# Conditioning (ada) projections moved to column-tiled fp32 matmuls, with later ada weight blocks fed straight from the raw ring

A Trainium2 kernel in Tile, reviewed for correctness before it was run.

## The reference

~~~python
import math
import jax
import jax.numpy as jnp
from jax import lax
import numpy as np
D_MODEL = 1024
BATCH = 1
SEQ = 512
DEPTH = 2
CTX_LEN = 256
GRID_W = 64
CONV_W = 4
EPS = 1e-6
LRU_WIDTH = D_MODEL
LRU_BLOCKS = 8
LRU_BW = LRU_WIDTH // LRU_BLOCKS
LRU_C = 8.0
GLA_HEADS = 4
GLA_DK = D_MODEL // 2
GLA_DV = D_MODEL
GLA_DKH = GLA_DK // GLA_HEADS
GLA_DVH = GLA_DV // GLA_HEADS
GLA_RANK = 16
GLA_TAU = 16.0
GLA_CHUNK = 64
SSD_INNER = 2 * D_MODEL
SSD_HEADDIM = 64
SSD_HEADS = SSD_INNER // SSD_HEADDIM
SSD_STATE = 128
SSD_GROUPS = 4
SSD_HPG = SSD_HEADS // SSD_GROUPS
SSD_XBC = SSD_INNER + 2 * SSD_GROUPS * SSD_STATE
SSD_CHUNK = 64
N_BRANCH = 3
IN_WIDTHS = (LRU_WIDTH, LRU_WIDTH, GLA_DK, GLA_DK, GLA_DV, GLA_DV, 2 * GLA_RANK,
             SSD_INNER, SSD_XBC, 2 * SSD_HEADS, N_BRANCH * D_MODEL)
IN_TOTAL = sum(IN_WIDTHS)
kernel_name = 'hybrid_lru_gla_ssd_prefix_dit'
def _split_cols(u):
    parts = []
    start = 0
    for w in IN_WIDTHS:
        parts.append(u[..., start:start + w])
        start += w
    return parts
def _rmsnorm(x, g):
    xf = x.astype(jnp.float32)
    y = xf * lax.rsqrt(jnp.mean(xf * xf, axis=-1, keepdims=True) + EPS)
    return (y * g.astype(jnp.float32)).astype(x.dtype)
def _to_col_major(h, rows):
    b, length, dm = h.shape
    return h.reshape(b, rows, GRID_W, dm).transpose(0, 2, 1, 3).reshape(b, length, dm)
def _from_col_major(h, rows):
    b, length, dm = h.shape
    return h.reshape(b, GRID_W, rows, dm).transpose(0, 2, 1, 3).reshape(b, length, dm)
def _dwconv(u, w, b, line_len):
    bn, length, ch = u.shape
    ul = u.reshape(bn, length // line_len, line_len, ch)
    left = (CONV_W - 1) // 2
    up = jnp.pad(ul, ((0, 0), (0, 0), (left, CONV_W - 1 - left), (0, 0)))
    out = b + w[0] * up[:, :, 0:line_len]
    for k in range(1, CONV_W):
        out = out + w[k] * up[:, :, k:k + line_len]
    return out.reshape(bn, length, ch)
def _flip(ts):
    return tuple(jnp.flip(t, axis=1) for t in ts)
def _bidir(step, ctx_f, lat_f, ctx_b, lat_b, s0, need_ctx):
    yc_f, sc_f = step(*ctx_f, s0)
    yl_f, _ = step(*lat_f, sc_f)
    yc_b, sc_b = step(*_flip(ctx_b), s0)
    yl_b, _ = step(*_flip(lat_b), sc_b)
    y_lat = yl_f + jnp.flip(yl_b, axis=1)
    y_ctx = yc_f + jnp.flip(yc_b, axis=1) if need_ctx else None
    return y_ctx, y_lat
def _to_chunks(t, chunk):
    b, length = t.shape[:2]
    return jnp.moveaxis(t.reshape((b, length // chunk, chunk) + t.shape[2:]), 1, 0)
def _from_chunks(t):
    n, b, chunk = t.shape[:3]
    return jnp.moveaxis(t, 0, 1).reshape((b, n * chunk) + t.shape[3:])
def _lru_gates(xa, wr, br, wi, bi, lam):
    bn, length, width = xa.shape
    xb = xa.reshape(bn, length, LRU_BLOCKS, LRU_BW)
    r = jax.nn.sigmoid(jnp.einsum('blnk,nkj->blnj', xb, wr).reshape(bn, length, width) + br)
    i = jax.nn.sigmoid(jnp.einsum('blnk,nkj->blnj', xb, wi).reshape(bn, length, width) + bi)
    log_a = (-LRU_C * jax.nn.softplus(-lam) * r).astype(jnp.float32)
    a = jnp.exp(log_a)
    b = jnp.sqrt(-jnp.expm1(2.0 * log_a)) * (i * xa).astype(jnp.float32)
    return a, b
def _lru_scan(a, b, h0):
    def combine(lhs, rhs):
        return lhs[0] * rhs[0], rhs[0] * lhs[1] + rhs[1]
    a_cum, h = lax.associative_scan(combine, (a, b), axis=1)
    h = h + a_cum * h0[:, None]
    return h, h[:, -1]
def _gla_chunked(q, k, v, logg, s0):
    mask = jnp.tril(jnp.ones((GLA_CHUNK, GLA_CHUNK), dtype=bool))
    def body(state, xs):
        qc, kc, vc, gc = xs
        bc = jnp.cumsum(gc, axis=1)
        btot = bc[:, -1]
        qe = qc * jnp.exp(bc)
        ke = kc * jnp.exp(-bc)
        att = jnp.where(mask, jnp.einsum('bthk,bshk->bhts', qe, ke), 0.0)
        o = jnp.einsum('bhts,bshv->bthv', att, vc) + jnp.einsum('bthk,bhkv->bthv', qe, state)
        kd = kc * jnp.exp(btot[:, None] - bc)
        state = state * jnp.exp(btot)[..., None] + jnp.einsum('bshk,bshv->bhkv', kd, vc)
        return state, o
    xs = tuple(_to_chunks(t, GLA_CHUNK) for t in (q, k, v, logg))
    state, o = lax.scan(body, s0, xs)
    return _from_chunks(o), state
def _gla_inputs(s, p):
    bn, length = s[2].shape[:2]
    q = (s[2] * GLA_DKH ** -0.5).reshape(bn, length, GLA_HEADS, GLA_DKH)
    k = s[3].reshape(bn, length, GLA_HEADS, GLA_DKH)
    v = s[4].reshape(bn, length, GLA_HEADS, GLA_DVH)
    low = s[6].reshape(bn, length, 2, GLA_RANK)
    dirs = []
    for d in range(2):
        z = jnp.einsum('blr,rk->blk', low[:, :, d], p['gla_alpha_up'][d]) + p['gla_alpha_b'][d]
        logg = jax.nn.log_sigmoid(z.astype(jnp.float32)) / GLA_TAU
        dirs.append((q, k, v, logg.reshape(bn, length, GLA_HEADS, GLA_DKH)))
    return dirs[0], dirs[1]
def _ssd_chunked(xdt, adt, bm, cm, s0):
    idx = jnp.arange(SSD_CHUNK)
    mask = (idx[:, None] >= idx[None, :])[None, :, :, None, None]
    def body(state, xs):
        xc, ac, bc, cc = xs
        cum = jnp.cumsum(ac, axis=1)
        seg = cum[:, :, None] - cum[:, None, :]
        lmat = jnp.exp(jnp.where(mask, seg, -jnp.inf))
        cb = jnp.einsum('btgn,bsgn->btsg', cc, bc)
        y = jnp.einsum('btsgh,bsghp->btghp', cb[..., None] * lmat, xc)
        y = y + jnp.einsum('btgn,bghnp->btghp', cc, state) * jnp.exp(cum)[..., None]
        dec = jnp.exp(cum[:, -1:] - cum)
        state = state * jnp.exp(cum[:, -1])[..., None, None] + jnp.einsum('bsgn,bsghp->bghnp', bc, xc * dec[..., None])
        return state, y
    xs = tuple(_to_chunks(t, SSD_CHUNK) for t in (xdt, adt, bm, cm))
    state, y = lax.scan(body, s0, xs)
    return _from_chunks(y), state
def _ssd_inputs(s, line_len, p):
    bn, length = s[8].shape[:2]
    xbc = jax.nn.silu(_dwconv(s[8], p['conv_c_w'], p['conv_c_b'], line_len))
    gn = SSD_GROUPS * SSD_STATE
    xs = xbc[..., :SSD_INNER].reshape(bn, length, SSD_GROUPS, SSD_HPG, SSD_HEADDIM)
    bm = xbc[..., SSD_INNER:SSD_INNER + gn].reshape(bn, length, SSD_GROUPS, SSD_STATE)
    cm = xbc[..., SSD_INNER + gn:].reshape(bn, length, SSD_GROUPS, SSD_STATE)
    dt_raw = s[9].reshape(bn, length, 2, SSD_HEADS).astype(jnp.float32)
    dirs = []
    for d in range(2):
        dt = jax.nn.softplus(dt_raw[:, :, d] + p['ssd_dt_bias'][d]).reshape(bn, length, SSD_GROUPS, SSD_HPG)
        a = -jnp.exp(p['ssd_a_log'][d].astype(jnp.float32)).reshape(SSD_GROUPS, SSD_HPG)
        dirs.append((xs * dt[..., None], dt * a, bm, cm))
    return xs, dirs[0], dirs[1]
def _finish(s, ya, yb, yc, xs, p):
    bn, length = s[1].shape[:2]
    pa = (ya * jax.nn.silu(s[1])) @ p['w_pa']
    ob = _rmsnorm(yb, p['gla_norm_g']).reshape(bn, length, GLA_DV) * jax.nn.silu(s[5])
    pb = ob @ p['w_pb']
    yc = (yc + p['ssd_d'].reshape(SSD_GROUPS, SSD_HPG, 1) * xs).reshape(bn, length, SSD_INNER)
    gsz = SSD_INNER // SSD_GROUPS
    oc = _rmsnorm((yc * jax.nn.silu(s[7])).reshape(bn, length, SSD_GROUPS, gsz),
                  p['ssd_norm_g'].reshape(SSD_GROUPS, gsz))
    pc = oc.reshape(bn, length, SSD_INNER) @ p['w_pc']
    g = jax.nn.sigmoid(s[10]).reshape(bn, length, N_BRANCH, D_MODEL)
    merged = g[:, :, 0] * pa + g[:, :, 1] * pb + g[:, :, 2] * pc
    return merged @ p['w_out']
def _mixer(h_ctx, h_lat, line_len, need_ctx, p):
    f32 = jnp.float32
    s_c = _split_cols(h_ctx @ p['w_in'])
    s_l = _split_cols(h_lat @ p['w_in'])
    bn = h_lat.shape[0]
    lc = h_ctx.shape[1]
    def lru_in(s, line):
        xa = _dwconv(s[0], p['conv_a_w'], p['conv_a_b'], line)
        return [_lru_gates(xa, p['lru_wr'][d], p['lru_br'][d], p['lru_wi'][d], p['lru_bi'][d], p['lru_lam'][d])
                for d in range(2)]
    a_c = lru_in(s_c, lc)
    a_l = lru_in(s_l, line_len)
    ya_c, ya_l = _bidir(_lru_scan, a_c[0], a_l[0], a_c[1], a_l[1],
                        jnp.zeros((bn, LRU_WIDTH), f32), need_ctx)
    bf_c, bb_c = _gla_inputs(s_c, p)
    bf_l, bb_l = _gla_inputs(s_l, p)
    yb_c, yb_l = _bidir(_gla_chunked, bf_c, bf_l, bb_c, bb_l,
                        jnp.zeros((bn, GLA_HEADS, GLA_DKH, GLA_DVH), f32), need_ctx)
    xs_c, cf_c, cb_c = _ssd_inputs(s_c, lc, p)
    xs_l, cf_l, cb_l = _ssd_inputs(s_l, line_len, p)
    yc_c, yc_l = _bidir(_ssd_chunked, cf_c, cf_l, cb_c, cb_l,
                        jnp.zeros((bn, SSD_GROUPS, SSD_HPG, SSD_STATE, SSD_HEADDIM), f32), need_ctx)
    out_lat = _finish(s_l, ya_l, yb_l, yc_l, xs_l, p)
    out_ctx = _finish(s_c, ya_c, yb_c, yc_c, xs_c, p) if need_ctx else None
    return out_ctx, out_lat
def setup_inputs(seed: int = 0) -> dict:
    key = jax.random.key(seed)
    ks = jax.random.split(key, 32)
    f32 = jnp.float32
    def nrm(k, shape, scale):
        return jax.random.normal(k, shape, f32) * scale
    L = DEPTH
    a0 = jax.random.uniform(ks[20], (L, 2, LRU_WIDTH), f32, 0.9, 0.999)
    p_a = a0 ** (1.0 / LRU_C)
    lru_lam = jnp.log(p_a) - jnp.log1p(-p_a)
    a_init = jax.random.uniform(ks[21], (L, 2, SSD_HEADS), f32, 1.0, 16.0)
    dt0 = jnp.exp(jax.random.uniform(ks[22], (L, 2, SSD_HEADS), f32, math.log(1e-3), math.log(1e-1)))
    return {
        'x': nrm(ks[0], (BATCH, SEQ, D_MODEL), 1.0),
        'c': nrm(ks[1], (BATCH, D_MODEL), 1.0),
        'ctx': nrm(ks[2], (BATCH, CTX_LEN, D_MODEL), 1.0),
        'c_ctx': nrm(ks[3], (D_MODEL,), 1.0),
        'ada_w': nrm(ks[4], (L, D_MODEL, 3 * D_MODEL), 0.5 * D_MODEL ** -0.5),
        'ada_b': nrm(ks[5], (L, 3 * D_MODEL), 0.01),
        'pre_g': 1.0 + nrm(ks[6], (L, D_MODEL), 0.05),
        'post_g': 1.0 + nrm(ks[7], (L, D_MODEL), 0.05),
        'w_in': nrm(ks[8], (L, D_MODEL, IN_TOTAL), D_MODEL ** -0.5),
        'conv_a_w': nrm(ks[9], (L, CONV_W, LRU_WIDTH), CONV_W ** -0.5),
        'conv_a_b': nrm(ks[10], (L, LRU_WIDTH), 0.01),
        'lru_wr': nrm(ks[11], (L, 2, LRU_BLOCKS, LRU_BW, LRU_BW), LRU_BW ** -0.5),
        'lru_br': nrm(ks[12], (L, 2, LRU_WIDTH), 0.01),
        'lru_wi': nrm(ks[13], (L, 2, LRU_BLOCKS, LRU_BW, LRU_BW), LRU_BW ** -0.5),
        'lru_bi': nrm(ks[14], (L, 2, LRU_WIDTH), 0.01),
        'lru_lam': lru_lam,
        'gla_alpha_up': nrm(ks[15], (L, 2, GLA_RANK, GLA_DK), GLA_RANK ** -0.5),
        'gla_alpha_b': nrm(ks[16], (L, 2, GLA_DK), 0.1),
        'gla_norm_g': 1.0 + nrm(ks[17], (L, GLA_DVH), 0.05),
        'conv_c_w': nrm(ks[18], (L, CONV_W, SSD_XBC), CONV_W ** -0.5),
        'conv_c_b': nrm(ks[19], (L, SSD_XBC), 0.01),
        'ssd_a_log': jnp.log(a_init),
        'ssd_dt_bias': dt0 + jnp.log(-jnp.expm1(-dt0)),
        'ssd_d': 1.0 + nrm(ks[23], (L, SSD_HEADS), 0.05),
        'ssd_norm_g': 1.0 + nrm(ks[24], (L, SSD_INNER), 0.05),
        'w_pa': nrm(ks[25], (L, LRU_WIDTH, D_MODEL), LRU_WIDTH ** -0.5),
        'w_pb': nrm(ks[26], (L, GLA_DV, D_MODEL), GLA_DV ** -0.5),
        'w_pc': nrm(ks[27], (L, SSD_INNER, D_MODEL), SSD_INNER ** -0.5),
        'w_out': nrm(ks[28], (L, D_MODEL, D_MODEL), D_MODEL ** -0.5),
    }
def reference(x, c, ctx, c_ctx, ada_w, ada_b, pre_g, post_g, w_in, conv_a_w, conv_a_b,
              lru_wr, lru_br, lru_wi, lru_bi, lru_lam, gla_alpha_up, gla_alpha_b, gla_norm_g,
              conv_c_w, conv_c_b, ssd_a_log, ssd_dt_bias, ssd_d, ssd_norm_g,
              w_pa, w_pb, w_pc, w_out):
    rows = x.shape[1] // GRID_W
    x_lat, x_ctx = x, ctx
    for l in range(DEPTH):
        p = {
            'w_in': w_in[l], 'conv_a_w': conv_a_w[l], 'conv_a_b': conv_a_b[l],
            'lru_wr': lru_wr[l], 'lru_br': lru_br[l], 'lru_wi': lru_wi[l], 'lru_bi': lru_bi[l],
            'lru_lam': lru_lam[l], 'gla_alpha_up': gla_alpha_up[l], 'gla_alpha_b': gla_alpha_b[l],
            'gla_norm_g': gla_norm_g[l], 'conv_c_w': conv_c_w[l], 'conv_c_b': conv_c_b[l],
            'ssd_a_log': ssd_a_log[l], 'ssd_dt_bias': ssd_dt_bias[l], 'ssd_d': ssd_d[l],
            'ssd_norm_g': ssd_norm_g[l], 'w_pa': w_pa[l], 'w_pb': w_pb[l], 'w_pc': w_pc[l],
            'w_out': w_out[l],
        }
        col_major = (l % 2 == 1)
        need_ctx = l < DEPTH - 1
        line_len = rows if col_major else GRID_W
        shift, scale, gate = jnp.split(jax.nn.silu(c) @ ada_w[l] + ada_b[l], 3, axis=-1)
        shift_c, scale_c, gate_c = jnp.split(jax.nn.silu(c_ctx) @ ada_w[l] + ada_b[l], 3, axis=-1)
        h_lat = _rmsnorm(x_lat, pre_g[l]) * (1.0 + scale[:, None]) + shift[:, None]
        h_ctx = _rmsnorm(x_ctx, pre_g[l]) * (1.0 + scale_c) + shift_c
        if col_major:
            h_lat = _to_col_major(h_lat, rows)
        o_ctx, o_lat = _mixer(h_ctx, h_lat, line_len, need_ctx, p)
        if col_major:
            o_lat = _from_col_major(o_lat, rows)
        x_lat = x_lat + gate[:, None] * _rmsnorm(o_lat, post_g[l])
        if need_ctx:
            x_ctx = x_ctx + gate_c * _rmsnorm(o_ctx, post_g[l])
    return x_lat
_drawn_inputs = setup_inputs
def setup_inputs(seed=0):
    import zlib
    import numpy as np
    out = dict(_drawn_inputs(seed))
    spreads = {}
    factors = {'ada_b': 2.895,
     'post_g': 2.804,
     'conv_a_b': 4.53,
     'lru_br': 64.0,
     'lru_bi': 64.0,
     'gla_alpha_b': 8.0,
     'gla_norm_g': 8.0,
     'conv_c_b': 8.0,
     'ssd_d': 8.0,
     'ssd_norm_g': 6.012}
    for name, (base, spread) in spreads.items():
        noise = np.random.default_rng([zlib.crc32(name.encode()), seed]).standard_normal(out[name].shape)
        drawn = base * np.exp(spread * noise) if base else spread * noise
        out[name] = jnp.asarray(drawn.astype(out[name].dtype))
    for name, factor in factors.items():
        out[name] = (out[name] * factor).astype(out[name].dtype)
    return out
~~~

## The kernel before

This version passed the check below.

Parts that the change does not touch are left out, as marked.

~~~python
from contextlib import ExitStack
import concourse.bass as bass
import concourse.tile as tile
from concourse import mybir
from concourse.masks import make_identity
from concourse._compat import with_exitstack
F32 = mybir.dt.float32
F32R = mybir.dt.float32r
I32 = mybir.dt.int32
AF = mybir.ActivationFunctionType
ALU = mybir.AluOpType
AX = mybir.AxisListType
PSUM = bass.MemoryType.PSUM
P = 128
D = 1024
KT = D // P
TC = 256
TL = 512
T = TC + TL
NCH = T // P
ROWS = 8
COLS = 64
EPS = 1e-6
DK_SCALE = 128 ** -0.5
O_S0 = 0
O_S1 = 1024
O_Q = 2048
O_K = 2560
O_V = 3072
O_S5 = 4096
O_LOW = 5120
O_Z = 5152
O_X = 7200
O_B = 9248
O_C = 9760
O_DT = 10272
O_G = 10336
R_PRE, R_POST, R_CAW, R_CAB, R_BR, R_BI, R_LAM, R_AB, R_GN = 0, 8, 16, 48, 56, 72, 88, 104, 112
N_P1 = 114
R_CCW, R_CCB = 0, 96
N_P2 = 120
R_ADA, R_SN = 0, 24
N_P3 = 40
LAT_CHUNKS = (2, 3, 4, 5)
FWD = [0, 1, 2, 3, 4, 5]
BWD = [1, 0, 5, 4, 3, 2]
LAT = 200
SLACK = {"PE": 1200, "DVE": 100, "ACT": 100, "POOL": 0, "SP": 0}
RING = 4
HAM_WINDOW = 3413
WPARTS = 4
G_EARLY = 2
GL_LATE = 3
W_LOW = 1
ADA_BLOCKS = (0, 4, 1, 5, 2, 6, 3, 7)
ACT_LOAD = 1283
ACT_SETS = {AF.Ln: "ln", AF.Sqrt: "sqrt", AF.Tanh: "exp", AF.Exp: "exp"}
class Cell:
    __slots__ = ("w", "we", "r", "re", "slots")
    def __init__(self, w=0.0):
        self.w, self.we, self.r, self.re, self.slots = w, None, 0.0, None, None
class Slots:
    def __init__(self, k, pool, tag, n, shape, dt=F32):
        self.k, self.pool, self.tag, self.shape, self.dt = k, pool, tag, shape, dt
        self.free = [(0.0, i) for i in range(n)]
    def take(self):
        self.free.sort()
        t, i = self.free.pop(0)
        ap = self.pool.tile(self.shape, self.dt, tag=f"{self.tag}{i}", name=self.k.nm(self.tag), bufs=1)
        c = self.k.cell(ap)
        c.w, c.slots = t, (self, i)
        return ap
class Stream:
    __slots__ = ("key", "gen", "prio", "seq", "cur", "urgent")
    def __init__(self, key, gen, prio, seq, urgent):
        self.key, self.gen, self.prio, self.seq, self.cur, self.urgent = key, gen, prio, seq, None, urgent
class Item:
    def __init__(self, key, units, body, need=(), ring="w", by_col=False, apart=False):
        self.key, self.units, self.body, self.need, self.ring, self.by_col = key, units, body, need, ring, by_col
        self.apart = apart
class Weights:
    def __init__(self, k, kk, nn, by_col, parts):
        self.k, self.kk, self.nn, self.by_col, self.parts = k, kk, nn, by_col, parts
        self.held = [True, True]
    def get(self, j, k, c0, n):
        p = c0 // (self.nn // 2) if self.by_col else k // (self.kk // 2)
        if self.by_col:
            c0 -= p * (self.nn // 2)
        else:
            k -= p * (self.kk // 2)
        return self.parts[p][2 + j][:, k, c0:c0 + n]
    def high(self, k, c0, n):
        return self.get(0, k, c0, n)
    def low(self, k, c0, n):
        return self.get(1, k, c0, n)
    def release(self, p):
        if self.held[p]:
            self.held[p] = False
            self.k.ahead -= 1
            self.k.free(*self.parts[p][:2])
class Sched:
    def __init__(self):
        self.streams = []
        self.done = set()
        self.cells = {}
        self.eng_free = {"PE": 0.0, "DVE": 0.0, "ACT": 0.0, "POOL": 0.0, "SP": 0.0}
        self.dma_free = 0.0
        self.warm_up = HAM_WINDOW
# ... lines 109 to 111 left out
    def cell(self, ap):
        n = ap.tensor.name
        c = self.cells.get(n)
        if c is None:
            c = self.cells[n] = Cell()
        return c
    def spawn(self, key, gen, prio=1, need=(), urgent=None):
        self.seq += 1
        def run():
            if need:
                yield ("need", need)
            yield from gen
        self.streams.append(Stream(key, run(), prio, self.seq, urgent))
    def start_of(self, eng, outs, ins, slack=LAT):
        r = self.eng_free[eng]
# ... lines 127 to 137 left out
    def any_op(self, ways, outs, ins):
# ... lines 139 to 142 left out
        start = self.start_of(eng, outs, ins)
        if eng == "PE":
            if start - self.eng_free[eng] > HAM_WINDOW:
                self.warm_up = HAM_WINDOW
# ... lines 147 to 177 left out
    def advance(self, s):
        try:
            self.label = s.key
            s.cur = next(s.gen)
        except StopIteration:
            self.done.add(s.key)
            self.streams.remove(s)
    def loop(self):
        while self.streams:
            best = None
            for s in list(self.streams):
                while s in self.streams:
                    c = s.cur
                    if c is None or (c[0] == "need" and all(n in self.done for n in c[1])) \
                            or (c[0] == "slots" and len(c[1].free) >= c[2]):
                        self.advance(s)
                        continue
                    break
                else:
                    continue
                if c[0] == "op":
                    for w, (eng, cost, _) in enumerate(c[1]):
# ... lines 200 to 205 left out
            if best is None:
                if not self.streams:
                    break
                if any(s.cur is None or (s.cur[0] == "need" and all(n in self.done for n in s.cur[1]))
                       or (s.cur[0] == "slots" and len(s.cur[1].free) >= s.cur[2]) for s in self.streams):
                    continue
                raise RuntimeError("stuck: " + "; ".join(
                    f"{s.key} {s.cur[1] if s.cur[0] == 'need' else s.cur[1].tag}" for s in self.streams))
            self.way = best[2]
            self.advance(best[1])
class Mixer(Sched):
    def __init__(self, ctx, tc, aps):
        super().__init__()
        self.tc = tc
        self.nc = tc.nc
# ... lines 221 to 223 left out
        sb = lambda name: ctx.enter_context(tc.tile_pool(name=name, bufs=1))
        self.cp = sb("consts")
        self.hp = sb("hpool")
        self.wp = sb("wpool")
        self.rp = sb("ring")
        ps = ctx.enter_context(tc.tile_pool(name="ps", bufs=1, space=PSUM))
        self.dp = ctx.enter_context(tc.tile_pool(name="dscr", bufs=1, space=bass.MemoryType.DRAM))
        self.pp = Slots(self, ps, "pp", 2, [P, 2, 512])
        self.px = Slots(self, ps, "aux", 4, [P, 512])
        self.ring = Slots(self, self.rp, "r", RING, [P, T])
        self.raws = {"w": Slots(self, self.wp, "raw", 2, [P, 1024])}
        self.whs = Slots(self, self.wp, "wh", WPARTS, [P, 512], F32R)
# ... lines 236 to 239 left out
    def pool(self, name, side):
        st = ExitStack()
        return st, st.enter_context(self.tc.tile_pool(name=self.nm(name), bufs=1, reuse_waits="tile", side=side))
    def act(self, out, in_, func, bias=None, scale=None, accum=None):
        kw = {}
        if bias is not None:
            kw["bias"] = bias
        if scale is not None:
            kw["scale"] = scale
        if accum is not None:
            kw["accum_out"] = accum
        aps = sum(not isinstance(x, (int, float)) for x in (bias, scale) if x is not None)
        cost = 0.83 * out.free_size() + 60 + 90 * aps
        def emit():
            st = ACT_SETS.get(func)
            self.nc.scalar.activation(out, in_, func, **kw)
            if st and st != self.act_set:
                self.act_set = st
                return ACT_LOAD
        yield from self.op("ACT", [out] + ([accum] if accum is not None else []), [in_, bias, scale], cost, emit)
    def copy(self, out, in_):
        n = out.free_size()
        yield from self.any_op([("ACT", 0.83 * n + 60, lambda: self.nc.scalar.copy(out, in_)),
                                ("DVE", self.vcost(n, in_, True), lambda: self.nc.vector.tensor_copy(out, in_))],
                               [out], [in_])
    def affine(self, out, in_, scale, bias):
        n = out.free_size()
        yield from self.any_op([("ACT", 0.83 * n + 240, lambda: self.nc.scalar.activation(
                                    out, in_, AF.Identity, scale=scale, bias=bias)),
                                ("DVE", self.vcost(n, in_, True) + 120, lambda: self.nc.vector.tensor_scalar(
                                    out, in_, scale, bias, ALU.mult, ALU.add))], [out], [in_, scale, bias])
    def sub(self, out, a, b, pool=False):
        n = out.free_size()
        ways = [("DVE", self.vcost(n, a), lambda: self.nc.vector.tensor_tensor(out, a, b, ALU.subtract))]
        if pool:
            ways.append(("POOL", 2.3 * n + 50, lambda: self.nc.gpsimd.tensor_tensor(out, a, b, ALU.subtract)))
        yield from self.any_op(ways, [out], [a, b])
    def vcost(self, n, x, fast=False):
        return (0.52 if fast and x.space != PSUM else 1.04) * n + 69
    def tt(self, out, a, b, op, pool=False):
        eng = self.nc.gpsimd if pool else self.nc.vector
        cost = 2.3 * out.free_size() + 50 if pool else self.vcost(out.free_size(), a)
        yield from self.op("POOL" if pool else "DVE", [out], [a, b], cost, lambda: eng.tensor_tensor(out, a, b, op))
    def stt(self, out, a, s, b, op0, op1):
        yield from self.op("DVE", [out], [a, s, b], self.vcost(out.free_size(), a) + 60 * (not isinstance(s, float)),
                           lambda: self.nc.vector.scalar_tensor_tensor(out, a, s, b, op0, op1))
    def ts(self, out, a, s1, s2, op0, op1=None, pool=False):
        eng = self.nc.gpsimd if pool else self.nc.vector
        cost = 2.3 * out.free_size() + 50 if pool else \
            self.vcost(out.free_size(), a, True) + 60 * sum(not isinstance(s, float) for s in (s1, s2) if s is not None)
        def emit():
            if op1 is None:
                eng.tensor_scalar(out, a, s1, s2, op0)
            else:
                eng.tensor_scalar(out, a, s1, s2, op0, op1)
        yield from self.op("POOL" if pool else "DVE", [out], [a, s1, s2], cost, emit)
    def vcopy(self, out, in_):
        yield from self.op("DVE", [out], [in_], self.vcost(out.free_size(), in_, True),
                           lambda: self.nc.vector.tensor_copy(out, in_))
    def scan(self, out, a, b, init):
        yield from self.op("DVE", [out], [a, b, init], self.vcost(out.free_size(), a),
                           lambda: self.nc.vector.tensor_tensor_scan(out, a, b, init, ALU.mult, ALU.add))
    def pred(self, out, mask, data):
        yield from self.op("DVE", [out], [mask, data], self.vcost(out.free_size(), data),
                           lambda: self.nc.vector.copy_predicated(out, mask, data))
    def mm(self, out, lhsT, rhs, start, stop):
        n, m = rhs.free_size(), lhsT.free_size()
        cost = (max(n, 2 * m) if rhs.dtype == F32R else 4 * max(n, m)) / 2.4 + 1
        yield from self.op("PE", [out], [lhsT, rhs], cost,
                           lambda: self.nc.tensor.matmul(out, lhsT, rhs, start=start, stop=stop))
    def tr(self, out, in_, n=P, base=0):
        idn = self.ident[base:base + n, base:base + n]
        yield from self.op("PE", [out], [in_, idn], 108, lambda: self.nc.tensor.transpose(out, in_, idn))
    def dma(self, out, in_, nbytes=None):
        nb = nbytes or out.free_size() * 4 * out.shape[0]
        yield from self.op("SP", [out], [in_], nb / 360.0, lambda: self.nc.sync.dma_start(out=out, in_=in_))
    def split(self, h, lo, x, scale=None, pool=False):
        if scale is None:
            yield from self.copy(h, x)
            yield from self.sub(lo, x, h.bitcast(F32), pool)
        else:
            yield from self.act(h, x, AF.Copy if isinstance(scale, float) else AF.Identity, scale=scale)
            yield from self.stt(lo, x, scale, h.bitcast(F32), ALU.mult, ALU.subtract)
    def consts(self):
        nc, cp = self.nc, self.cp
        self.ident = cp.tile([P, P], F32, name="ident")
        make_identity(nc, self.ident)
        self.ones = cp.tile([P, P], F32, name="ones")
        nc.gpsimd.memset(self.ones, 1.0)
        self.mlt = cp.tile([P, P], F32, name="mlt")
        nc.gpsimd.affine_select(out=self.mlt, in_=self.ones, pattern=[[-1, P]], compare_op=ALU.is_gt,
                                fill=0.0, base=0, channel_multiplier=1)
        self.one = cp.tile([P, 1], F32, name="one")
        nc.gpsimd.memset(self.one, 1.0)
        self.eps = cp.tile([P, 1], F32, name="eps")
        nc.gpsimd.memset(self.eps, EPS)
        self.mhalf = cp.tile([P, 1], F32, name="mhalf")
        nc.gpsimd.memset(self.mhalf, -0.5)
    def conditioning(self):
        cp, a = self.cp, self.a
        rt = yield from self.acquire(self.ring)
        rows = rt[:16, :P]
        yield from self.dma(rows[0:8, :], a["c"].rearrange("o (k p) -> (o k) p", p=P))
        yield from self.dma(rows[8:16, :], a["c_ctx"].rearrange("(k p) -> k p", p=P))
        ps = yield from self.acquire(self.px)
        yield from self.tr(ps[:, :16], rows, 16)
        th = cp.tile([P, 16], F32, name="cth")
        yield from self.act(th, ps[:, :16], AF.Tanh, scale=0.5)
        sc = cp.tile([P, 2, KT], F32, name="csilu")
        yield from self.stt(sc, th.rearrange("p (j k) -> p j k", j=2), 1.0,
                            ps[:, :16].rearrange("p (j k) -> p j k", j=2), ALU.add, ALU.mult)
        self.free(rt, ps)
        self.scf = cp.tile([P, KT, 2], F32, name="cfull")
        yield from self.ts(self.scf.rearrange("p k j -> p j k"), sc, 0.5, None, ALU.mult)
        self.sc = cp.tile([P, KT, 4], F32R, name="csplit")
        scv = self.sc.rearrange("p k (a j) -> p a j k", a=2)
        yield from self.split(scv[:, 0], scv[:, 1], sc, 0.5)
    def param_rows(self, l):
        a = self.a
        fold = lambda x: x.rearrange("(k p) -> k p", p=P)
        fold2 = lambda x: x.rearrange("w (k p) -> (w k) p", p=P)
        return [(2, R_ADA, fold(a["ada_b"][l])), (0, R_PRE, fold(a["pre_g"][l])), (2, R_SN, fold(a["ssd_norm_g"][l])),
                (0, R_POST, fold(a["post_g"][l])), (0, R_CAW, fold2(a["conv_a_w"][l])), (0, R_CAB, fold(a["conv_a_b"][l])),
                (0, R_BR, fold2(a["lru_br"][l])), (0, R_BI, fold2(a["lru_bi"][l])), (0, R_LAM, fold2(a["lru_lam"][l])),
                (0, R_AB, fold2(a["gla_alpha_b"][l])), (0, R_GN, fold(a["gla_norm_g"][l])),
                (1, R_CCW, fold2(a["conv_c_w"][l])), (1, R_CCB, fold(a["conv_c_b"][l]))]
    def param_loads(self, l, q, n=13):
        if "rows" not in q:
            q["tiles"] = yield from self.acquire(self.ring, 3)
            q["rows"] = self.param_rows(l)
        for _ in range(min(n, len(q["rows"]))):
            i, r, src = q["rows"].pop(0)
            yield from self.dma(q["tiles"][i][r:r + src.shape[0], :P], src)
        if not q["rows"]:
            self.done.add(("rows", l))
    def params(self, l, q):
        cp = self.cp
        yield from self.param_loads(l, q)
        tiles = q["tiles"]
        r1, r2, r3 = (t[:, :P] for t in tiles)
        ps = yield from self.acquire(self.px)
        yield from self.tr(ps[:, 0:N_P3], r3[:N_P3, :], N_P3)
        yield from self.tr(ps[:, 128:128 + N_P1], r1[:N_P1, :], N_P1)
        yield from self.tr(ps[:, 256:256 + N_P2], r2[:N_P2, :], N_P2)
        q["p1"] = p1 = cp.tile([P, N_P1], F32, name=self.nm("p1"))
        q["p2"] = p2 = cp.tile([P, N_P2], F32, name=self.nm("p2"))
        q["p3"] = p3 = cp.tile([P, N_P3], F32, name=self.nm("p3"))
        yield from self.vcopy(p3[:, :R_SN], ps[:, :R_SN])
        yield from self.ts(p3[:, R_SN:], ps[:, R_SN:N_P3], 0.5, None, ALU.mult)
        yield from self.vcopy(p1, ps[:, 128:128 + N_P1])
        yield from self.ts(p2, ps[:, 256:256 + N_P2], 0.5, None, ALU.mult)
        self.free(ps, *tiles)
        self.spawn(("par2", l), self.params2(l, q), 3, [("adal", 1)])
    def params2(self, l, q):
        cp, a, p1 = self.cp, self.a, q["p1"]
        yield from self.ts(p1[:, R_BR:R_LAM], p1[:, R_BR:R_LAM], 0.5, None, ALU.mult)
        yield from self.ts(p1[:, R_GN:], p1[:, R_GN:], 0.5, None, ALU.mult)
        lam = p1[:, R_LAM:R_LAM + 16]
        mx = cp.tile([P, 16], F32, name=self.nm("lmx"))
        ab = cp.tile([P, 16], F32, name=self.nm("lab"))
        yield from self.ts(mx, lam, -1.0, 0.0, ALU.mult, ALU.max)
        yield from self.stt(ab, mx, 2.0, lam, ALU.mult, ALU.add)
        yield from self.act(ab, ab, AF.Exp, scale=-1.0)
        yield from self.act(ab, ab, AF.Ln, bias=self.one)
        yield from self.tt(mx, mx, ab, ALU.add)
        q["c4"] = c4 = cp.tile([P, 16], F32, name=self.nm("c4"))
        q["n4"] = n4 = cp.tile([P, 16], F32, name=self.nm("n4"))
        yield from self.ts(c4, mx, 4.0, None, ALU.mult)
        yield from self.ts(n4, mx, -4.0, None, ALU.mult)
        nal = cp.tile([64, 1], F32, name=self.nm("nal"))
        dtb = cp.tile([64, 1], F32, name=self.nm("dtb"))
        yield from self.dma(nal, a["ssd_a_log"][l].rearrange("d (h o) -> (d h) o", o=1))
        yield from self.dma(dtb, a["ssd_dt_bias"][l].rearrange("d (h o) -> (d h) o", o=1))
        yield from self.act(nal, nal, AF.Exp)
        yield from self.ts(nal, nal, -1.0, None, ALU.mult)
        drep = cp.tile([P, 32], F32, name=self.nm("drep"))
        yield from self.dma(drep, a["ssd_d"][l].partition_broadcast(P))
        q["nal"], q["dtb"], q["drep"] = nal, dtb, drep
    def ada_alloc(self, q):
        q["mod"] = self.cp.tile([P, 24, 2], F32, name=self.nm("mod"))
        q["shift"] = q["mod"][:, 0:8, :]
        q["asc"] = self.cp.tile([P, 8, 2], F32, name=self.nm("asc"))
        q["gp"] = self.cp.tile([P, 8, 2], F32, name=self.nm("gp"))
    def ada_out(self, l, q, ps, c0, n, parts=2):
        rt = yield from self.acquire(self.ring)
        r = 2 * parts
        row = rt[:r, :n]
        yield from self.copy(row, ps[:r, :n])
        m, t = n // P, c0 // P
        for i in range(m):
            yield from self.tr(ps[:, i * r:i * r + r], row[:, i * P:(i + 1) * P], r)
        self.free(rt)
        pv = ps[:, :r * m].rearrange("p (m a j) -> p m a j", a=parts, j=2)
        mod = q["mod"][:, t:t + m, :]
        bias = q["p3"][:, R_ADA + t:R_ADA + t + m].unsqueeze(2).to_broadcast([P, m, 2])
        yield from self.tt(mod, pv[:, :, 0, :], bias, ALU.add)
        if parts == 2:
            yield from self.tt(mod, mod, pv[:, :, 1, :], ALU.add)
        self.free(ps)
        col = lambda r: q["p1"][:, r + t % 8:r + t % 8 + m].unsqueeze(2).to_broadcast([P, m, 2])
        if 8 <= t < 16:
            yield from self.stt(q["asc"][:, t - 8:t - 8 + m, :], mod, 1.0, col(R_PRE), ALU.add, ALU.mult)
        if t >= 16:
            yield from self.tt(q["gp"][:, t - 16:t - 16 + m, :], mod, col(R_POST), ALU.mult)
        for i in range(m):
            self.done.add(("mod", l, t + i))
    def ada_load(self, l, q, raws):
        for blk in ADA_BLOCKS:
            raw = yield from self.acquire(raws)
            yield from self.dma(raw, self.a["ada_w"][l][:, blk * 256:(blk + 1) * 256].rearrange("(k p) n -> p k n", p=P))
            self.first.append(raw)
            self.done.add(("adal", blk))
            yield from self.param_loads(l, q, 5)
    def ada_first(self, l, q):
        for blk in ADA_BLOCKS:
            ps = yield from self.acquire(self.px)
            yield ("need", [("adal", blk)])
            raw = self.first.pop(0)
            for k in range(KT):
                yield from self.mm(ps[:2, :256], self.scf[:, k, :], raw[:, k], k == 0, k == KT - 1)
            self.free(raw)
            self.spawn(("adaf", blk), self.ada_out(l, q, ps, blk * 256, 256, 1), 0, [("par", 0)])
    def it_ada(self, l, q, t):
        def body(us):
            ps = yield from self.acquire(self.px)
            for k in range(KT):
                if k == KT // 2:
                    us.release(0)
                    yield ("need", [us.second])
                yield from self.mm(ps[:4, :P], self.sc[:, k, :], us.high(k, 0, P), k == 0, False)
                yield from self.mm(ps[:4, :P], self.sc[:, k, :], us.low(k, 0, P), False, k == KT - 1)
            self.spawn(("ada", l, t), self.ada_out(l, q, ps, t * P, P), 1)
        return Item(("ada0", l, t), ([(0, self.a["ada_w"][l][:, t * P:(t + 1) * P])], KT, P), body)
    def loader(self, items):
        for i, it in enumerate(items):
            pieces, kk, nn = it.units
            if it.ring != "w":
                yield ("need", [("open", it.ring)])
            raw = yield from self.acquire(self.raws[it.ring])
            rv = raw[:, :kk * nn].rearrange("p (k n) -> p k n", k=kk)
            for c0, src in pieces:
                yield from self.dma(rv[:, :, c0:c0 + src.shape[1]], src.rearrange("(k p) n -> p k n", p=P))
            self.rawq.append((raw, rv))
            self.done.add(("raw", i))
    def splitter(self, items):
        for i, it in enumerate(items):
            _, kk, nn = it.units
            yield ("need", [("raw", i)])
            raw, rv = self.rawq.pop(0)
            kp, np_ = (kk, nn // 2) if it.by_col else (kk // 2, nn)
            w = Weights(self, kk, nn, it.by_col, [])
            for p in range(2):
                h = yield from self.acquire(self.whs)
                lo = yield from self.acquire(self.wls)
                hv = h[:, :kp * np_].rearrange("p (k n) -> p k n", k=kp)
                lv = lo[:, :kp * np_].rearrange("p (k n) -> p k n", k=kp)
                yield from self.split(hv, lv, rv[:, :, p * np_:(p + 1) * np_] if it.by_col
                                      else rv[:, p * kp:(p + 1) * kp, :])
                w.parts.append((h, lo, hv, lv))
                if p == 0:
                    self.wq.append(w)
                self.done.add(("split", i, p))
                self.ahead += 1
            self.free(raw)
    def main(self, items):
        for i, it in enumerate(items):
            if it.need:
                yield ("need", it.need)
            yield ("need", [("split", i, 0)])
            w = self.wq.pop(0)
            w.second = ("split", i, 1)
            if it.apart:
                self.spawn(it.key, self.item(it, w), 2)
            else:
                yield from self.item(it, w)
                self.done.add(it.key)
    def item(self, it, w):
        yield from it.body(w)
        for p in range(2):
            w.release(p)
    def PV(self, ps, full, rows=P):
        return ps[:rows].rearrange("p a b -> p (a b)")[:, 512 - TC:] if full else ps[:rows, 1, :]
    def SV(self, t, full):
        return t if full else t[:, TC:T]
    def acc(self, ps, us, xh, xl, full, c0=0, rows=P):
        spans = ([(ps[:rows, 0, 512 - TC:], 0, TC)] if full else []) + [(ps[:rows, 1, :], TC, T)]
        n = len(xh)
        for k in range(n):
            if k == (0 if us.by_col else n // 2) and (c0 or not us.by_col):
                yield ("need", [us.second])
            h, lo = us.high(k, c0, rows), us.low(k, c0, rows)
            for i, (w, x) in enumerate(((h, xh[k]), (h, xl[k]), (lo, xh[k]))):
                for out, t0, t1 in spans:
                    yield from self.mm(out, w, x[:, t0:t1], k == 0 and i == 0, k == n - 1 and i == 2)
            if k == n // 2 - 1 and not us.by_col:
                us.release(0)
    def w_cols(self, l, col, n=P):
        return ([(0, self.a["w_in"][l][:, col:col + n])], KT, n)
    def acc_first(self, ps, us, l, rows=P):
        for pairs in ((0, 1), (2,)):
            for k in range(KT):
                yield ("need", [("hk", l, p, k) for p in pairs] + ([us.second] if k >= KT // 2 else []))
                h, lo = us.high(k, 0, rows), us.low(k, 0, rows)
                for i, (w, x) in enumerate(((h, self.hh[k]), (h, self.hl[k]), (lo, self.hh[k]))):
                    for p in pairs:
                        if p == 0:
                            out, mv = ps[:rows, 0, 512 - TC:], x[:, :TC]
                        else:
                            out = self.rows_of(ps[:rows, 1, :], l, p)
                            mv = self.rows_of(x[:, TC:], l, p)
                        yield from self.mm(out, w, mv, k == 0 and i == 0, k == KT - 1 and i == 2)
    def proj(self, us, full, first=None):
        ps = yield from self.acquire(self.pp)
# ... lines 553 to 557 left out
    def conv(self, ps, full, l, w, b, dst):
        yield from self.act(self.SV(dst, full), self.PV(ps, full), AF.Identity, bias=b, scale=w[1])
        line = COLS if l % 2 == 0 else ROWS
        segs = [(ps[:, 1, :], dst[:, TC:], line)] + ([(ps[:, 0, 512 - TC:], dst[:, :TC], TC)] if full else [])
# ... lines 562 to 572 left out
    def rstd(self, r, ss, width):
        yield from self.op("POOL", [r], [ss], 150, lambda: self.nc.gpsimd.tensor_scalar(
            r, ss, 1.0 / width, EPS, ALU.mult, ALU.add))
        yield from self.op("POOL", [r], [r], 450, lambda: self.nc.gpsimd.tensor_tensor(r, r, self.mhalf, ALU.pow))
    def norm_tile(self, pool, x, junk):
        ss = pool.tile([P, 1], F32, name=self.nm("ss"))
        yield from self.act(junk, x, AF.Square, accum=ss)
        yield from self.rstd(ss, ss, D)
        yield from self.ts(x, x, ss, None, ALU.mult)
    def alloc_h(self):
        self.hh = [self.hp.tile([P, T], F32R, tag=f"hh{k}", name=self.nm("hh")) for k in range(KT)]
        self.hl = [self.hp.tile([P, T], F32R, tag=f"hl{k}", name=self.nm("hl")) for k in range(KT)]
# ... lines 585 to 593 left out
    def make_h(self, l, q, xn, pair):
        for i in range(2):
            self.spawn(("hp", l, pair, i), self.make_h_part(l, q, xn, pair, range(i, KT, 2)), 1)
        yield ("need", [("hp", l, pair, i) for i in range(2)])
    def make_h_part(self, l, q, xn, pair, ks):
        j = 1 if pair == 0 else 0
        for k in ks:
            yield ("need", [("mod", l, k), ("mod", l, 8 + k)])
            ps = yield from self.acquire(self.px)
            for i, x in enumerate(xn):
                yield from self.tr(ps[:, i * P:(i + 1) * P], x[:, k * P:(k + 1) * P])
            ft = yield from self.acquire(self.ring)
            f = ft[:, :2 * P]
            sc, sh = q["asc"][:, k, j:j + 1], q["shift"][:, k, j:j + 1]
            yield from self.affine(f, ps[:, :2 * P], sc, sh)
            self.free(ps)
            if pair == 0:
                yield from self.split(self.hh[k][:, :TC], self.hl[k][:, :TC], f, pool=True)
            else:
                r0 = (pair - 1) * 4
                yield from self.split(self.perm(self.hh[k], l)[:, r0:r0 + 4], self.perm(self.hl[k], l)[:, r0:r0 + 4],
                                      f.rearrange("p (r w) -> p r w", r=4), pool=True)
            self.free(ft)
            self.done.add(("hk", l, pair, k))
    def it_dt(self, S):
        l = S.l
        need = [("hk", l, p, 0) for p in (0, 1)]
        units = ([(0, self.a["w_in"][l][:, O_DT:O_DT + 64]), (64, self.a["w_in"][l][:, O_LOW:O_LOW + 32])], KT, 96)
        def tail(ps):
            raw = yield from self.acquire(self.ring)
            yield from self.copy(raw[:96], self.PV(ps, True, 96))
            self.free(ps)
            self.spawn(("dt", l), self.ssd_dt(S, raw), 1, [("par2", l)])
        def body(us):
# ... lines 628 to 632 left out
            self.spawn(("dte", l), tail(ps), 0)
        return Item(("dt0", l), units, body, need, apart=True)
    def ssd_dt(self, S, raw):
        q = S.q
        S.lowd = self.dp.tile([32, T], F32, tag="lowd", name=self.nm("lowd"), bufs=2)
# ... lines 638 to 641 left out
        dt, ab, lnd, cum, dtdec, ecum = (t.rearrange("p c s -> p (c s)")[:64] if len(t.shape) == 3 else t[:64]
                                         for t in held)
        yield from self.ts(dt, raw[:64], q["dtb"], 0.0, ALU.add, ALU.max)
        yield from self.act(ab, raw[:64], AF.Abs, bias=q["dtb"])
        self.free(raw)
        yield from self.act(ab, ab, AF.Exp, scale=-1.0)
        yield from self.act(ab, ab, AF.Ln, bias=self.one[:64])
        yield from self.tt(dt, dt, ab, ALU.add)
        yield from self.ts(ab, dt, q["nal"], None, ALU.mult)
        for c in range(NCH):
            s = slice(c * P, (c + 1) * P)
            yield from self.scan(cum[0:32, s], self.ones[0:32, :], ab[0:32, s], 0.0)
            yield from self.scan(cum[32:64, s][:, ::-1], self.ones[32:64, :], ab[32:64, s][:, ::-1], 0.0)
        S.cumd = self.dp.tile([64, T], F32, tag="cumd", name=self.nm("cumd"), bufs=2)
        yield from self.dma(S.cumd, cum)
        yield from self.ts(lnd, dt, 1e-37, None, ALU.max)
        yield from self.act(lnd, lnd, AF.Ln)
        yield from self.tt(lnd, lnd, cum, ALU.subtract)
        cv = cum.rearrange("p (c s) -> p c s", c=NCH)
        tot = S.tp.tile([64, NCH], F32, name=self.nm("tot"))
# ... lines 662 to 668 left out
        etot = S.tp.tile([64, NCH], F32, name=self.nm("etot"))
        yield from self.act(etot, tot, AF.Exp)
        for c2 in range(0, NCH, 2):
            ps = yield from self.acquire(self.px)
            for i in range(2):
                s = slice((c2 + i) * P, (c2 + i + 1) * P)
                for j, src in enumerate((lnd, dtdec, ecum)):
                    yield from self.tr(ps[:, i * 256 + j * 64:i * 256 + j * 64 + 64], src[:, s], 64)
                yield from self.tr(ps[:, i * 256 + 192:i * 256 + 224], dt[32:64, s], 32, 32)
            yield from self.vcopy(S.tokp[:, c2:c2 + 2, :], ps.rearrange("p (i n) -> p i n", i=2)[:, :, :224])
# ... lines 679 to 688 left out
    def ssd_xbc(self, S, ps, t, full, dst):
# ... lines 690 to 696 left out
        self.free(th)
    def to_tok(self, src, dst, low=None):
        for c0, n in ((0, 4), (4, 2)):
            ps = yield from self.acquire(self.px)
# ... lines 701 to 1372 left out
    def it_wout(self, S, pair, n, kh):
# ... lines 1374 to 1388 left out
        def body(us):
            if n == 0 and kh == 0:
                o = yield from self.acquire(S.o_, 2)
                x = yield from self.acquire(S.x_in, 2)
                S.o = (o, x, [S.e_.tile([P, 4], F32, name=self.nm("ss")) for _ in range(2)])
# ... lines 1394 to 1412 left out
    def gate_rows(self, S):
# ... lines 1414 to 1422 left out
        gpd = self.dp.tile([n, D], F32, tag="gpd", name=self.nm("gpd"), bufs=2)
# ... lines 1424 to 1427 left out
    def post(self, S, pair, o, x, ss):
        def tile_(i):
            r = S.e_.tile([P, 1], F32, name=self.nm("r"))
# ... lines 1431 to 1510 left out
    def start(self, q, st, ip, src):
# ... lines 1512 to 1518 left out
        xs = [ip.tile([P, D], F32, name=self.nm("x")) for _ in range(NCH)]
# ... lines 1520 to 1531 left out
    def run(self):
        a = self.a
        with self.tc.manual_schedule():
# ... lines 1535 to 1540 left out
            x1 = [self.dp.tile([P, D], F32, tag=f"x1_{i}", name=self.nm("x1")) for i in range(NCH)]
# ... lines 1542 to 1554 left out
class Layer:
    def __init__(self, k, l, q, need_ctx, xsrc, xdst, qn):
        self.k, self.l, self.q, self.nc_, self.xsrc, self.xdst, self.qn = k, l, q, need_ctx, xsrc, xdst, qn
        self.t0 = 0 if need_ctx else TC
# ... lines 1559 to 1561 left out
    def open_c(self):
        k = self.k
        dt = lambda s, j: k.dp.tile([P, T], F32, tag=f"{s}{j}", name=k.nm(s), bufs=2)
# ... lines 1565 to 1568 left out
        self.acc = [op.tile([P, T], F32, tag=f"acc{j}", name=k.nm("acc")) for j in range(8)]
# ... lines 1570 to 1573 left out
        self.ones_r = c.tile([P, P], F32R, name=k.nm("ones"))
        k.nc.vector.tensor_copy(self.ones_r, k.ones)
        self.tokp = c.tile([P, NCH, 224], F32, name=k.nm("tokp"))
        self.etr = c.tile([P, NCH, 64], F32, name=k.nm("etr"))
# ... lines 1578 to 1593 left out
    def open_b(self):
# ... lines 1595 to 1597 left out
        self.up = b.tile([P, 2, 512], F32R, name=k.nm("up"))
        self.low = b.tile([P, T], F32R, name=k.nm("low"))
# ... lines 1600 to 1636 left out
    def open_m(self):
# ... lines 1638 to 1640 left out
        self.mh = [m.tile([P, T], F32R, tag=f"mh{j}", name=k.nm("mh")) for j in range(KT)]
        self.ml = [m.tile([P, T], F32R, tag=f"ml{j}", name=k.nm("ml")) for j in range(KT)]
        self.gp = [m.tile([P, D], F32, name=k.nm("gp")) for _ in range(2 if self.nc_ else 1)]
# ... lines 1644 to 1668 left out
_INS = ['x', 'c', 'ctx', 'c_ctx', 'ada_w', 'ada_b', 'pre_g', 'post_g', 'w_in', 'conv_a_w', 'conv_a_b',
# ... lines 1670 to 1672 left out
_OUTS = [((1, 512, 1024), 'float32')]
def kernel(**inputs):
# ... lines 1675 to 1681 left out
    for name in _INS:
        a = _np.ascontiguousarray(inputs[name])
        arrays[f"in_{name}_dram"] = a
        args.append(nc.dram_tensor(f"in_{name}_dram", a.shape, _mybir.dt.from_np(a.dtype), kind="ExternalInput").ap())
    for i, (shape, dtype) in enumerate(_OUTS):
        dt = _mybir.dt.from_np(_np.dtype(dtype))
        args.append(nc.dram_tensor(f"out_{i}_dram", shape, dt, kind="ExternalOutput").ap())
# ... lines 1689 to 1694 left out
~~~

## The change

The two conditioning vectors fill only two output rows, so the change packs four column tiles of the PE array. Contraction chunk k goes to tile k % 4, and the four partial sums are added after the transpose by one reduce. The same fp32 path now serves both the first blocks and the later ones, so the later ada blocks no longer need the high/low float32r split. Their items are marked `direct`: the splitter hands the raw tile to the body, which frees split slots and takes these items out of the main matmul order.

~~~diff
--- before.py
+++ after.py
@@ -74,11 +74,12 @@
     __slots__ = ("key", "gen", "prio", "seq", "cur", "urgent")
     def __init__(self, key, gen, prio, seq, urgent):
         self.key, self.gen, self.prio, self.seq, self.cur, self.urgent = key, gen, prio, seq, None, urgent
 class Item:
-    def __init__(self, key, units, body, need=(), ring="w", by_col=False, apart=False):
+    def __init__(self, key, units, body, need=(), ring="w", by_col=False, apart=False, direct=False):
         self.key, self.units, self.body, self.need, self.ring, self.by_col = key, units, body, need, ring, by_col
         self.apart = apart
+        self.direct = direct
 class Weights:
     def __init__(self, k, kk, nn, by_col, parts):
         self.k, self.kk, self.nn, self.by_col, self.parts = k, kk, nn, by_col, parts
         self.held = [True, True]
@@ -348,13 +349,11 @@
         sc = cp.tile([P, 2, KT], F32, name="csilu")
         yield from self.stt(sc, th.rearrange("p (j k) -> p j k", j=2), 1.0,
                             ps[:, :16].rearrange("p (j k) -> p j k", j=2), ALU.add, ALU.mult)
         self.free(rt, ps)
-        self.scf = cp.tile([P, KT, 2], F32, name="cfull")
-        yield from self.ts(self.scf.rearrange("p k j -> p j k"), sc, 0.5, None, ALU.mult)
-        self.sc = cp.tile([P, KT, 4], F32R, name="csplit")
-        scv = self.sc.rearrange("p k (a j) -> p a j k", a=2)
-        yield from self.split(scv[:, 0], scv[:, 1], sc, 0.5)
+        self.scf = cp.tile([P, 2 * KT + 30], F32, name="cfull")
+        yield from self.op("POOL", [self.scf], [], 100, lambda: self.nc.gpsimd.memset(self.scf, 0.0))
+        yield from self.ts(self.scf[:, :2 * KT].rearrange("p (k j) -> p j k", j=2), sc, 0.5, None, ALU.mult)
     def param_rows(self, l):
         a = self.a
         fold = lambda x: x.rearrange("(k p) -> k p", p=P)
         fold2 = lambda x: x.rearrange("w (k p) -> (w k) p", p=P)
@@ -419,23 +418,26 @@
         q["mod"] = self.cp.tile([P, 24, 2], F32, name=self.nm("mod"))
         q["shift"] = q["mod"][:, 0:8, :]
         q["asc"] = self.cp.tile([P, 8, 2], F32, name=self.nm("asc"))
         q["gp"] = self.cp.tile([P, 8, 2], F32, name=self.nm("gp"))
-    def ada_out(self, l, q, ps, c0, n, parts=2):
+    def ada_mm(self, ps, w, k):
+        j = k % 4
+        out, lt = ps[32 * j:32 * j + 32], self.scf[:, 2 * k:2 * k + 32]
+        yield from self.op("PE", [ps], [self.scf, w], w.free_size() / 2.4, lambda: self.nc.tensor.matmul(
+            out, lt, w, start=k < 4, stop=k >= 4, tile_position=(0, 32 * j)))
+    def ada_out(self, l, q, ps, c0, n):
         rt = yield from self.acquire(self.ring)
-        r = 2 * parts
-        row = rt[:r, :n]
-        yield from self.copy(row, ps[:r, :n])
+        row = rt[:, :n]
+        yield from self.copy(row, ps[:, :n])
         m, t = n // P, c0 // P
         for i in range(m):
-            yield from self.tr(ps[:, i * r:i * r + r], row[:, i * P:(i + 1) * P], r)
+            yield from self.tr(ps[:, i * P:(i + 1) * P], row[:, i * P:(i + 1) * P])
         self.free(rt)
-        pv = ps[:, :r * m].rearrange("p (m a j) -> p m a j", a=parts, j=2)
+        pv = ps[:, :n].rearrange("p (m a s) -> p m s a", m=m, a=4)[:, :, 0:2, :]
         mod = q["mod"][:, t:t + m, :]
         bias = q["p3"][:, R_ADA + t:R_ADA + t + m].unsqueeze(2).to_broadcast([P, m, 2])
-        yield from self.tt(mod, pv[:, :, 0, :], bias, ALU.add)
-        if parts == 2:
-            yield from self.tt(mod, mod, pv[:, :, 1, :], ALU.add)
+        yield from self.op("DVE", [mod], [ps], 80, lambda: self.nc.vector.tensor_reduce(mod, pv, AX.X, ALU.add))
+        yield from self.tt(mod, mod, bias, ALU.add)
         self.free(ps)
         col = lambda r: q["p1"][:, r + t % 8:r + t % 8 + m].unsqueeze(2).to_broadcast([P, m, 2])
         if 8 <= t < 16:
             yield from self.stt(q["asc"][:, t - 8:t - 8 + m, :], mod, 1.0, col(R_PRE), ALU.add, ALU.mult)
@@ -455,22 +457,19 @@
             ps = yield from self.acquire(self.px)
             yield ("need", [("adal", blk)])
             raw = self.first.pop(0)
             for k in range(KT):
-                yield from self.mm(ps[:2, :256], self.scf[:, k, :], raw[:, k], k == 0, k == KT - 1)
+                yield from self.ada_mm(ps[:, :256], raw[:, k], k)
             self.free(raw)
-            self.spawn(("adaf", blk), self.ada_out(l, q, ps, blk * 256, 256, 1), 0, [("par", 0)])
+            self.spawn(("adaf", blk), self.ada_out(l, q, ps, blk * 256, 256), 0, [("par", 0)])
     def it_ada(self, l, q, t):
-        def body(us):
+        def body(raw, rv):
             ps = yield from self.acquire(self.px)
             for k in range(KT):
-                if k == KT // 2:
-                    us.release(0)
-                    yield ("need", [us.second])
-                yield from self.mm(ps[:4, :P], self.sc[:, k, :], us.high(k, 0, P), k == 0, False)
-                yield from self.mm(ps[:4, :P], self.sc[:, k, :], us.low(k, 0, P), False, k == KT - 1)
-            self.spawn(("ada", l, t), self.ada_out(l, q, ps, t * P, P), 1)
-        return Item(("ada0", l, t), ([(0, self.a["ada_w"][l][:, t * P:(t + 1) * P])], KT, P), body)
+                yield from self.ada_mm(ps[:, :P], rv[:, k], k)
+            self.free(raw)
+            yield from self.ada_out(l, q, ps, t * P, P)
+        return Item(("ada0", l, t), ([(0, self.a["ada_w"][l][:, t * P:(t + 1) * P])], KT, P), body, direct=True)
     def loader(self, items):
         for i, it in enumerate(items):
             pieces, kk, nn = it.units
             if it.ring != "w":
@@ -485,8 +484,11 @@
         for i, it in enumerate(items):
             _, kk, nn = it.units
             yield ("need", [("raw", i)])
             raw, rv = self.rawq.pop(0)
+            if it.direct:
+                self.spawn(it.key, it.body(raw, rv), 1)
+                continue
             kp, np_ = (kk, nn // 2) if it.by_col else (kk // 2, nn)
             w = Weights(self, kk, nn, it.by_col, [])
             for p in range(2):
                 h = yield from self.acquire(self.whs)
@@ -502,8 +504,10 @@
                 self.ahead += 1
             self.free(raw)
     def main(self, items):
         for i, it in enumerate(items):
+            if it.direct:
+                continue
             if it.need:
                 yield ("need", it.need)
             yield ("need", [("split", i, 0)])
             w = self.wq.pop(0)
~~~

## The check

The check is the build for the chip, then a run in the instruction-level simulator with its race detector on. The run must end, and the outputs must be finite and agree with the reference within bounds. The ways it can end:

A. it passes
B. a data race: two accesses to the same memory (SBUF, PSUM or DRAM) that nothing orders, a PSUM bank conflict among them
C. a semaphore race: a wait that different increments can meet, or an increment or clear that is not ordered with a wait and can change what the wait sees
D. deadlock or hang: instructions wait on each other for ever, whether the build finds the cycle, the simulator stops, or the run times out
E. NaN or inf turns up in an output or on the way
F. wrong values: finite, but they differ from the reference by more than the check allows
G. a read of memory that was never written or still holds another tile's data, or an access out of bounds
H. the build refuses the kernel: no space, an operand or instruction that the hardware rules do not allow, or a check of the builder such as low-precision accumulation
I. the chip stops the program with an error

## The review, before the run

**PSUM accumulation.** `ada_mm` writes `ps[32*j:32*j+32]` with `start=k < 4, stop=k >= 4`.
- Quadrant j receives exactly two matmuls, k=j (start) and k=j+4 (accumulate), so four groups are open in one bank at once.
- The Trainium skill's PSUM page says a start clears written-bits over the bank times only the quadrants written, and that groups in different quadrants are independent. The start for k=1 therefore leaves quadrant 0 alone.
- `aux` is [P, 512] fp32, one bank. Four `aux` plus two double-bank `pp` make eight banks, unchanged.

**Operand placement.** `lhsT` and `rhs` start at partition 0 and the output at 32j. `tile_position=(0, 32 * j)` matches, as the TensorE page requires. M is 32, K is 128 and N is 256 or 128. Both operands are fp32. Whether the builder takes fp32 at column 96 is not shown, but the 4×4 packing measured on that page uses that column.

**Stationary slice.** `scf` has 2*8+30 = 46 columns.
- For k=7 the slice is 14:46, in bounds.
- Columns 16:46 are zero from the Pool memset. Columns 0:16 are then written by `ts`, which is ordered after the memset as an overlapping write.
- Rows 32j+2 to 32j+31 of the product are unwanted but finite, so no unwritten bytes reach the copy.

**Layout.** `scf[:, 2k+jj]` holds vector jj, chunk k.
- Output row 32a+s carries vector s of tile a for s<2.
- After the 128×128 transposes, `ps[p, i*128+32a+s]` holds it.
- `"p (m a s) -> p m s a"` with a=4 gives s=32. The slice 0:2 and the reduce over the last axis give [P, m, 2], which is the shape of `mod`. Bias is then added in place.
- The sum covers k=0..7 once each.

**Reuse of `ps`.** `copy` reads all `ps[:, :n]` before the transposes overwrite it. The reduce reads it before `self.free(ps)`. These are ordinary tracked dependencies on one tile. `rt` is freed after its transposes, and all 128 of its rows were written.

**Raw ring.** The raw tile is [P, 1024] fp32 and `rv` is [P, 8, 128].
- The body frees `raw` after its eighth matmul, and `rv` is not used later. The next DMA into that slot waits on PE reads.
- The splitter still pops `rawq` once per item.
- `main` skips direct items, and the splitter pushes no `wq` entry for them. Both keep the same enumerate index for `("split", i, p)`.
- `ahead` is neither raised nor lowered for direct items.

**Slots.** An ada stream holds `px` while asking for one `ring` tile, as before.
- `params` holds three of the four ring tiles while asking for one `px`. For the direct items, whose `ada_out` has no need on `("par", l)`, the fourth ring tile lets one `ada_out` finish and return a `px`, so that visible pair does not close a cycle.
- At most two ada bodies hold raws.

**Order of Python values, the place deserving the least trust.** Direct bodies no longer wait for their place in `main`. `ada_out` reads `q["p3"]` and `q["p1"]` without a need on `("par", l)`.
- The old spawn had no such need either, but `main` kept it later.
- The splitter leads `main` by about two split items (`WPARTS` = 4 halves). Layer 0 projections need `hk`, which needs `mod`, which needs `("par", 0)`. An ada item behind at least three split items is therefore covered for layer 0.
- Layer 1 depends on hidden spawn code.
- The key `("ada", l, t)` no longer exists. Visible consumers use `("mod", l, t)`, which `ada_out` still marks. A hidden need on the old key would end in "stuck".

**Numerics.** Plain fp32 replaces the float32r high/low pairs, and the four-term sum is fp32. Accuracy should not fall.

**Space.** `csplit` (128 bytes per partition) is gone and `cfull` grows from 64 to 184 bytes, so the total does not grow.

**Builder calls.** `tensor_reduce(mod, pv, AX.X, ALU.add)` is positional. `AX` was already defined in the file, which suggests an established use. The source is a single PSUM tensor, which is allowed.

Chances: A 0.78, B 0.02, C 0.01, D 0.05, E 0.01, F 0.04, G 0.02, H 0.06, I 0.01.

Forecast: A

## The result

The version passed the check. It also gave the right result on a Trainium2 chip.

## Which parts matter

Each of these was run through the same check:

- the change without its part at lines 352 to 356 (from `self.scf = cp.tile([P, KT, 2], F32, name="cfull")`) of the kernel before: was refused by the build ("IndexError: slice (Some(0), Some(32), None) for dimension 1 is out of range [0, 8] for [128, 8, 2] /   line 182, in advance: s.cur = next(s.gen) /   line 124, in run: yield from gen")

## Why

The check passed and the chip gave the right result. The change therefore holds as a whole. Only one part was run separately, and the other slips below are marked "not run".

**Four accumulation groups in one bank.** `ada_mm` writes `ps[32 * j:32 * j + 32]` with `j = k % 4` and `start=k < 4, stop=k >= 4`.
- Quadrant 0 receives k=0 and 4, quadrant 1 k=1 and 5, quadrant 2 k=2 and 6, quadrant 3 k=3 and 7. Each quadrant is started once and added to once.
- The Trainium skill's "PSUM — Partial Sum Buffer" says that a start clears the written-bits of the bank only in the quadrants written, so the start of k=1 leaves the sum of k=0 alone.
- With `start=k == 0`, quadrants 1 to 3 would add onto whatever the bank's previous user left wherever the bits were still set (not run). With a start on every k, the second matmul of each quadrant would overwrite the first and half the contraction would be lost (not run).

**Stationary slices.** `self.scf[:, 2 * k:2 * k + 32]` needs a flat two-dimensional tile with 30 columns after the 16 real ones.
- k=7 reads 14:46, and the tile has 2*8+30 = 46 columns.
- The run that kept the old `[P, KT, 2]` tile was refused: "slice (Some(0), Some(32), None) for dimension 1 is out of range [0, 8] for [128, 8, 2]". That is the k=0 slice meeting the old shape, so the new `cfull` is necessary to the rest.
- That run does not test the padding's value. Without the memset, columns 16:46 would never be written, and the matmuls would read memory that was never written (not run).

**Rows that nobody wants.** Thirty of the 32 rows of each quadrant hold products of other chunks' columns or of zeros. They are finite and, because M is 32, every partition of `ps` is written. So `copy(row, ps[:, :n])` and the full transposes read only written data. A two-column stationary operand would have left 30 rows per quadrant unwritten, and the copy would have read them (not run).

**Layout of the sum.** After the transposes, column `i*128 + 32a + s` holds vector s of column tile a, for s below 2.
- `"p (m a s) -> p m s a"` with `[:, :, 0:2, :]` gives `[P, m, 2, 4]`. The reduce over the last axis adds the four partial sums into `[P, m, 2]`.
- Reducing over s instead of a would mix the two vectors and leave four values where `mod` holds two (not run).

**Direct items.** The splitter still pops `rawq` once per item before `continue`, so raw tiles stay in step. It pushes no `wq` entry for a direct item, and `main` skips the same item. Both loops still count a skipped item in `enumerate`, so `("split", i, p)` keeps its number. If `main` did not skip, it would need `("split", i, 0)`, which nobody marks, and the loop would raise "stuck" (not run).

**Reuse of the raw slot.** In `it_ada`, `self.free(raw)` follows the eighth matmul in code order, and `rv` is not used after it. The loader's next DMA into that slot must then wait for the PE reads.

**What is not settled.** Called from a direct body, `ada_out` reads `q["p1"]` and `q["p3"]` without a need on `("par", l)`, and the item list is left out. The pass shows that the parameters existed in time for this order, not that any order would do. The old key `("ada", l, t)` is no longer spawned; no hidden need on it can remain unmet, since the loop finished. No run separates the start flags, the padding or the reduce.

## On a chip

Little is left open here, because the version was also reported right on a Trainium2 chip, which covers the four open groups in one bank and the fp32 column tiles on silicon for that run. No speed figure is shown, and whether the packing gains time is open. This rests on the reported chip result and on nothing else shown.

## The review in hindsight

The forecast was right. The step that decided it was the count "Quadrant j receives exactly two matmuls, k=j (start) and k=j+4 (accumulate)" together with the rule that a start clears only the quadrants it writes. The trace of `"p (m a s) -> p m s a"` to a `[P, m, 2]` sum closed the wrong-value case, and "For k=7 the slice is 14:46, in bounds" closed the case that the one partial run later touched.

The doubt over fp32 at column 96 was left open, and a refusal there would have been H; the build accepted it. The doubt over `q["p3"]` and `q["p1"]` was placed fairly, since the spawn code and item order that settle it are left out. The passing run answers it for this order only.

## What to carry to other kernels

When a matmul is spread over column tiles, count the start and accumulate flags per 32-partition quadrant of each bank, not per bank alone. When the stationary slice is widened to the full 32 columns, check that the tile's shape admits that slice, that the tile is long enough for the last slice and that it is written throughout; the run with the old tile shape failed at the first slice. When items leave a shared queue, check that producer and consumer skip the same ones and that every remaining pop and index still lines up.
